# A change to a kernel

A Trainium2 kernel in raw Bass. Each change is traced through the code before it is run; then its result is given, and at the end why.

## The inputs

From the reference program:

~~~python
D_MODEL = 1024
BATCH = 1
SEQ = 512
DEPTH = 1
D_RNN = D_MODEL
RNN_HEADS = 8
RNN_HEAD_DIM = D_RNN // RNN_HEADS
RNN_CONV_WIDTH = 4
RGLRU_C = 8.0
D_CONV = D_MODEL
CONF_KERNEL = 31
D_FF = ((8 * D_MODEL // 3 + 127) // 128) * 128
N_BRANCH = 2
N_SUBLAYER = 3
FFN_RES_WEIGHT = 0.5
DEEPNORM_ALPHA = (2.0 * DEPTH) ** 0.25
DEEPNORM_BETA = (8.0 * DEPTH) ** -0.25
LN_EPS = 1e-5
IN_SPLITS = (D_RNN, 2 * D_RNN, 2 * D_RNN + 2 * D_CONV, 2 * D_RNN + 2 * D_CONV + D_MODEL)
D_IN = 2 * D_RNN + 2 * D_CONV + N_BRANCH * D_MODEL
_first_inputs = first_inputs
_narrow_inputs = first_inputs
MEM_LEN = 256
EPS = 1e-6
ROPE_BASE = 10000.0
RET_HEADS = 8
RET_QK_WIDTH = D_MODEL // 2
RET_V_WIDTH = D_MODEL
RET_DK = RET_QK_WIDTH // RET_HEADS
RET_DV = RET_V_WIDTH // RET_HEADS
CHUNK = 128
S5_WIDTH = D_MODEL
S5_GROUP = 16
S5_GROUPS = S5_WIDTH // S5_GROUP
S5_STATE = 64
D_MIX = RET_V_WIDTH + S5_WIDTH
IN_COLS = 2 * RET_QK_WIDTH + 2 * RET_V_WIDTH + 2 * S5_WIDTH
XA_HEADS = 4
def setup_inputs(seed=0):
    out = dict(first_inputs(seed))
    for name, value in second_inputs(seed + 1).items():
        if name != "x":
            out[name + "_2"] = value
    return out
def setup_inputs(seed=0):
    import zlib
    import numpy as np
    out = dict(_drawn_inputs(seed))
    spreads = {}
    factors = {'norm1_g_2': 8.0,
     'ret_gn_g_2': 8.0,
     's5_a_re_2': 64.0,
     's5_a_im_2': 64.0,
     's5_log_dt_2': 64.0,
     's5_b_re_2': 64.0,
     's5_b_im_2': 64.0,
     's5_c_re_2': 64.0,
     's5_c_im_2': 64.0,
     's5_d_2': 2.868,
     's5_glu_w_2': 8.0,
     's5_glu_b_2': 64.0,
     'norm2_g_2': 8.0,
     'norm_mem_g_2': 8.0,
     'norm_f_g_2': 8.72}
    for name, (base, spread) in spreads.items():
        noise = np.random.default_rng([zlib.crc32(name.encode()), seed]).standard_normal(out[name].shape)
        drawn = base * np.exp(spread * noise) if base else spread * noise
        out[name] = __import__('jax').numpy.asarray(drawn.astype(out[name].dtype))
    for name, factor in factors.items():
        out[name] = (out[name] * factor).astype(out[name].dtype)
    return out
~~~

## The kernel

This version passes the check below. Parts that the changes do not touch are left out, as marked.

~~~python
from contextlib import ExitStack
import numpy as np
import concourse.bass as bass
from concourse import mybir
F32 = mybir.dt.float32
F32R = mybir.dt.float32r
I32 = mybir.dt.int32
ACT = mybir.ActivationFunctionType
ALU = mybir.AluOpType
AX = mybir.AxisListType
P = 128
D = 1024
KT = D // P
# ... lines 14 to 17 left out
CH = 2048
# ... lines 19 to 26 left out
DK = 64
# ... lines 28 to 46 left out
CB, UB, CN = {}, {}, {}
_c, _u = 0, 1
for _name, _n, _uses in PHASES:
    CB[_name], UB[_name], CN[_name] = _c, _u, _n
# ... lines 51 to 53 left out
PGROUPS = [
# ... lines 55 to 63 left out
for _g, _rows in enumerate(PGROUPS):
    _at = _g * P
    for _name, _n in _rows:
        COL[_name] = _at
        _at += _n
# ... lines 69 to 74 stand in the diff
    with ctx:
        BASE = 16512
        def at(name, kb, shape, dt=F32):
            return nc.alloc_sbuf_tensor_at(name, shape, dt, offset=BASE + int(kb * 1024))
        WRAW = at("w_raw", 0, [P, 2, CH])
        WHI = at("w_hi", 16, [P, 2, CH], F32R)
        WLO = at("w_lo", 32, [P, 2, CH], F32R)
        X = at("x_res", 48, [P, KT, L])
        UH = at("u_hi", 64, [P, KT, L], F32R)
        UL = at("u_lo", 80, [P, KT, L], F32R)
        H0 = 96
# ... lines 86 to 89 left out
        GLU = at("glu", H0, [P, KT, L + GPAD])
        HB = at("conv_out", H0 + 17, [P, KT, L])
        WRI = at("rglru_w", H0 + 66, [P, 2 * KT, P])
        XC = at("xr_conv", H0 + 33, [P, KT, L])
        XR = at("xr_pad", H0 + 49, [P, KT, L + 8])
# ... lines 95 to 99 left out
        YA = at("ya", H0 + 33, [P, KT, L])
        STG = at("stage4k", H0 + 81, [P, 2, L])
        IT = at("rnn_i", H0 + 81, [P, 2, L])
# ... lines 103 to 109 stand in the diff
        SGB = at("sig_gate_b", T0, [P, KT, L])
        UT = at("u_f32", T0, [P, 2, L])
        SQ = at("squares", T0 + 4, [P, 2, L])
        RT = at("root", T0 + 8, [P, L])
        RSTD = at("rstd", T0 + 10, [P, L])
# ... lines 115 to 183 left out
        IDENT = at("ident", S0, [P, P])
        ONES = at("ones_d", S0 + 0.5, [P, P])
        PR = at("param_cols", S0 + 1, [P, 5 * P])
        MOD = at("mod_cols", S0 + 3.5, [P, ADA_ALL])
        MODX = at("mod_derived", S0 + 3.8125, [P, 6 * KT])
        SC = at("silu_c", S0 + 4.0, [P, KT])
        LAM = at("lam_cols", S0 + 4.0625, [P, 8, KT])
        ONE1 = at("ones_col", S0 + 4.375, [P, 8])
        EPSC = at("eps_cols", S0 + 4.4375, [P, 8])
        ACC = at("ada_acc", S0 + 4.5, [P, 4, P])
        ONEH = at("ones_head", S0 + 4.5, [P, P])
        CONSTC = at("const_cols", S0 + 6.5, [P, 32])
        PS = ctx.enter_context(nc.psum_tensor("ps", [P, 8, 512], F32))
        MODP = PS[:, 4, 0:ADA_ALL]
        sga_dram = nc.dram_tensor("sga_scratch", (P, KT, L), F32, kind="Internal").ap()
        sgb_dram = nc.dram_tensor("sgb_scratch", (P, KT, L), F32, kind="Internal").ap()
        u_dram = nc.dram_tensor("u_scratch", (KT * P, TC * NC_), F32, kind="Internal").ap()
# ... lines 201 to 208 stand in the diff
                 "rnn_sqrt yh_ready yl_ready sgb_store sgb_load sga_load conf_silu ch_ready cl_ready "
                 "yb_sum mg_hi mg_lo out_done lam_step conv31 conv31p s5_load s5_pow_load s5_expand s5_t "
                 "s5_col s5_step s5_act c_t ct_ready u_store u_load w_ready wt_t wt_ready kv_mm k_ready "
# ... lines 212 to 215 left out
                 "s_sum p_scaled p_t pt_ready o_mm oa_ready oh ol yo_ready out_t or_ready out_store "
                 "consts_load dec_load0 dec_load1 s5_ranged s5_pows").split()
# ... lines 218 to 223 stand in the diff
        col = lambda name, f: PR[:, COL[name] + f:COL[name] + f + 1]
        block = ctx.enter_context(nc.Block())
# ... lines 226 to 247 stand in the diff
                    v = I[name]
                    src = v.rearrange("k (t p) -> (k t) p", p=P) if n != 8 or len(v.shape) == 2 else row(v)
                    rows(g, r0, src, n)
                    r0 += n
# ... lines 252 to 254 left out
            def load(s_, k, n_lo, src, first=False):
                if not first:
                    sp.wait_ge(s["w_lo"], n_lo)
                sp.dma_start(WRAW[:, s_, 0:src.shape[1] * src.shape[2]].rearrange("p (k n) -> p k n", n=src.shape[2]),
                             src).then_inc(w_load[s_], 16)
            def stream(ph, srcs, its=None, after=None):
                b, m = CB[ph], len(srcs)
                its = its or CN[ph] // m
                with sp.Fori(0, its) as i:
                    for j, src in enumerate(srcs):
                        load(j % 2, None, b + m * i + (j - 1), src(i))
                    if after:
                        after(i)
            def cols8(w, c0, step):
                return lambda i: wk8(w)[:, :, bass.ds(c0 + i * step, 256)]
            def ffn(ph, wg, wu, first=False):
                srcs = [cols8(wg, 0, 256), cols8(wu, 0, 256)]
                if not first:
# ... lines 273 to 306 stand in the diff
            sp.dma_start(WRI[:, KT:2 * KT], I["rglru_w_i"].rearrange("h d e -> d h e")).then_inc(s["wri_load"], 16)
            simple("gr", I["w_in"], D)
            simple("gb", I["w_in"], 5 * D)
            simple("ga", I["w_in"], 4 * D)
# ... lines 311 to 314 left out
            down("down2", I["ffn2_w_down"])
            simple("u", I["w_in_2"], 3 * D)
            simple("v", I["w_in_2"], D)
            simple("gs5", I["w_in_2"], 4 * D)
# ... lines 319 to 323 left out
            stream("wout_s", [lambda i: wk8(I["w_out_2"][:, D:2 * D])[:, :, bass.ds(i * 512, 256)],
                              lambda i: wk8(I["w_out_2"][:, D:2 * D])[:, :, bass.ds(i * 512 + 256, 256)]])
# ... lines 326 to 329 left out
            for t in range(TT):
                sp.wait_ge(s["or_ready"], t + 1)
                sp.dma_start(out[0, t * P:(t + 1) * P, :], OR[:, t]).then_inc(s["out_store"], 16)
            sp.wait_ge(s["out_store"], 16 * TT)
        @block.gpsimd
        def _(pool):
            nc.gpsimd.memset(ONES[:], 1.0 / D).then_inc(s["ones_ready"], 1)
# ... lines 337 to 360 stand in the diff
            for f in range(POOL_CONV):
                pool.wait_ge(s["free0"], UB["conf"] + f // 2 + 1)
                if f == 0:
                    pool.wait_ge(s["pads_ready"], 1)
                for k in range(CONV_C):
                    src = GLU[:, f, k + 2:k + 2 + L]
                    w = col("conf_dw_w_a", 8 * k + f)
                    n = (2 * CONV_C - 1) * f + 2 * k
                    if k == 0:
                        nc.gpsimd.tensor_scalar(HB[:, f], src, w, col("conf_dw_b", f), ALU.mult, ALU.add).then_inc(s["conv31p"], 1)
                        continue
                    pool.wait_ge(s["conv31p"], n - 1)
                    nc.gpsimd.tensor_scalar(TAP[:], src, w, None, ALU.mult).then_inc(s["conv31p"], 1)
                    pool.wait_ge(s["conv31p"], n)
                    nc.gpsimd.tensor_tensor(HB[:, f], HB[:, f], TAP[:], ALU.add).then_inc(s["conv31p"], 1)
            pool.wait_ge(s["mm"], CB["u"])
# ... lines 377 to 384 left out
            pool.dma_start(DB[:].rearrange("p g e -> p (g e)"), I["s5_d_2"].to_broadcast([P, D])).then_inc(s["s5_pow_load"], 16)
            nc.gpsimd.memset(VS[:, :, :, 0:1], 0.0).then_inc(s["ones_ready"], 1)
            nc.gpsimd.memset(ONEH[:], 1.0 / P).then_inc(s["ones_ready"], 1)
            pool.wait_ge(s["ul_ready"], 32)
            pool.dma_start(POSI[:], I["positions_2"].to_broadcast([P, L])).then_inc(s["rope_load"], 16)
# ... lines 390 to 393 left out
            pool.wait_ge(s["free1"], UB["u"] + 2)
            pool.wait_ge(s["free0"], UB["u"] + 2)
# ... lines 396 to 431 left out
        def _(act):
            A = nc.scalar.activation
            def hi(slot, half, n):
                act.wait_ge(w_load[slot], 16 * (half + 1))
                act.wait_ge(s["mm"], n - 1)
                A(WHI[:, slot], WRAW[:, slot], ACT.Copy).then_inc(s["w_hi"], 1)
# ... lines 438 to 440 left out
            def ln_modulate_hi(n_xn, name, scale, shift, n_y):
                for f in range(KT + 1):
# ... lines 443 to 445 left out
                    if f:
                        act.wait_ge(s["y_ready"], n_y + f)
                        A(UH[:, f - 1], X[:, f - 1], ACT.Identity, scale=scale(f - 1), bias=shift(f - 1)).then_inc(s["uh_ready"], 1)
            def modulate_hi(call, scale, shift, src=X, ready=None):
                for f in range(KT):
                    if ready:
                        act.wait_ge(ready[0], ready[1] + f + 1)
                    A(UH[:, f], src[:, f], ACT.Identity, scale=scale(f), bias=shift(f)).then_inc(s["uh_ready"], 1)
            ncall = [0]
            def norm(ready, src=X, eps=0):
                c = ncall[0]
                ncall[0] += 1
                for f in range(KT):
# ... lines 459 to 461 left out
                    A(SQ[:, f % 2], src[:, f], ACT.Square).then_inc(s["sq_ready"], 1)
# ... lines 463 to 466 left out
            act.wait_ge(s["param_t"], 1)
            A(PR[:, 0:PROWS[0]], PS[:, 5, 0:PROWS[0]], ACT.Copy).then_inc(s["c_cols"], 1)
            act.wait_ge(s["c_cols"], 1)
            A(SC[:], PR[:, COL["c"]:COL["c"] + 8], ACT.Silu).then_inc(s["silu_c"], 1)
            A(EPSC[:, 2:3], PR[:, 0:1], ACT.Copy).then_inc(s["free0"], 1)
# ... lines 472 to 484 stand in the diff
                    act.wait_ge(s["mm"], CB[ph] + 2 * i + 1)
                    act.wait_ge(s["free1"], UB[ph] + i)
                    A(SIL[:], PS[:, 0:2], ACT.Silu).then_inc(s["free0"], 1)
                    hi_step(ph, i, 2, 1)
                    act.wait_ge(s["free1"], UB[ph] + i + 1)
                    A(HH[:, bass.ds(2 * i, 2)], HF[:], ACT.Copy).then_inc(s["hid_hi"], 1)
            def split_only(ph, m, its):
# ... lines 492 to 499 stand in the diff
            split_only("down1", 4, 4)
            norm(lambda f: (s["xc_ready"], 0 + f + 1), X)
            ln_modulate_hi(0, "ln1", lambda f: MODX[:, 16 + f:17 + f], lambda f: MOD[:, SH2 + f:SH2 + f + 1], 0)
            with act.Fori(0, 4) as i:
                hi_step("conf", i, 2, 0)
                hi_step("conf", i, 2, 1)
                act.wait_ge(s["mm"], CB["conf"] + 2 * i + 2)
                act.wait_ge(s["free0"], UB["conf"] + i)
                A(STG[:], PS[:, 2:4], ACT.Sigmoid).then_inc(s["free1"], 1)
            act.wait_ge(s["pads_ready"], 2)
            with act.Fori(0, 2) as i:
                for j in range(2):
                    hi_step("xr", i, 2, j)
                    act.wait_ge(s["mm"], CB["xr"] + 2 * i + j + 1)
                    A(XR[:, bass.ds(4 * i + 2 * j, 2), 8:8 + L], PS[:, 2 * j:2 * j + 2], ACT.Copy).then_inc(free[j], 1)
            with act.Fori(0, 2) as i:
                for j in range(2):
                    hi_step("gr", i, 2, j)
                    act.wait_ge(s["mm"], CB["gr"] + 2 * i + j + 1)
                    A(G[:, bass.ds(4 * i + 2 * j, 2)], PS[:, 2 * j:2 * j + 2], ACT.Gelu_apprx_tanh).then_inc(free[j], 1)
# ... lines 520 to 739 left out
            for t in range(TT):
                act.wait_ge(s["out_t"], t + 1)
                A(OR[:, t], PS[:, 4 + 2 * (t % 2):6 + 2 * (t % 2)].rearrange("p b n -> p (b n)"), ACT.Copy).then_inc(s["or_ready"], 1)
        @block.vector
        def _(dve):
            V = nc.vector
            def lo(slot, n):
                dve.wait_ge(s["w_hi"], n + 1)
                V.tensor_tensor(WLO[:, slot], WRAW[:, slot], WHI[:, slot].bitcast(F32), ALU.subtract).then_inc(s["w_lo"], 1)
            def lo_step(ph, i, m, j):
                lo(j % 2, CB[ph] + m * i + (j + 2))
            def modulate_lo(call, scale, shift, ready=None, src=X):
                for f in range(KT + 1):
                    n = 8 * call + f
                    if f < KT:
                        if ready:
                            dve.wait_ge(ready[0], ready[1] + f + 1)
                        if n >= 2:
                            dve.wait_ge(s["ul_ready"], n - 1)
                        V.tensor_scalar(UT[:, f % 2], src[:, f], scale(f), shift(f), ALU.mult, ALU.add).then_inc(s["ut_ready"], 1)
                    if f:
                        dve.wait_ge(s["ut_ready"], n)
                        dve.wait_ge(s["uh_ready"], n)
                        V.tensor_tensor(UL[:, f - 1], UT[:, (f - 1) % 2], UH[:, f - 1].bitcast(F32), ALU.subtract).then_inc(s["ul_ready"], 1)
            ncall = [0]
            def norm(src, centered):
                c = ncall[0]
                ncall[0] += 1
                if centered:
                    dve.wait_ge(s["mean_done"], c + 1)
                    for f in range(KT):
                        V.tensor_tensor(src[:, f], src[:, f], PS[:, 6], ALU.subtract).then_inc(s["xc_ready"], 1)
                dve.wait_ge(s["root_ready"], c + 1)
                V.reciprocal(RSTD[:], RT[:]).then_inc(s["rstd_ready"], 1)
                dve.wait_ge(s["rstd_ready"], c + 1)
                for f in range(KT):
# ... lines 776 to 814 stand in the diff
                ins.then_inc(s["lam_step"], 1)
                dve.wait_ge(s["lam_step"], step[0])
            dve.wait_ge(s["param_cols"], 4)
            lam = PR[:, COL["rglru_lambda"]:COL["rglru_lambda"] + 8]
# ... lines 819 to 829 left out
                chain(V.scalar_tensor_tensor(out=p, in0=p, scalar=1.0 / n, in1=z2, op0=ALU.add, op1=ALU.mult))
            chain(V.scalar_tensor_tensor(out=p, in0=p, scalar=1.0, in1=z, op0=ALU.add, op1=ALU.mult))
# ... lines 832 to 840 stand in the diff
                    V.tensor_tensor(HF[:], SIL[:], PS[:, 2:4], ALU.mult).then_inc(s["free1"], 1)
# ... lines 842 to 847 stand in the diff
                dve.wait_ge(free[slot], k)
# ... lines 849 to 873 stand in the diff
            norm(X, True)
            modulate_lo(1, lambda f: MODX[:, 16 + f:17 + f], lambda f: MOD[:, SH2 + f:SH2 + f + 1],
                        ready=(s["y_ready"], 0))
            taps = [(f, k) for f in range(POOL_CONV, KT) for k in range(CONV_C)]
            done = [0]
            def conv_taps(n):
                for f, k in taps[done[0]:done[0] + n]:
                    src = GLU[:, f, k + 2:k + 2 + L]
                    w = col("conf_dw_w_a", 8 * k + f)
                    if k == 0:
                        dve.wait_ge(s["free0"], UB["conf"] + f // 2 + 1)
                        ins = V.tensor_scalar(HB[:, f], src, w, col("conf_dw_b", f), ALU.mult, ALU.add)
                    else:
                        dve.wait_ge(s["conv31"], done[0])
# ... lines 888 to 891 left out
            for i in range(4):
                lo_step("conf", i, 2, 0)
                lo_step("conf", i, 2, 1)
                dve.wait_ge(s["free1"], UB["conf"] + i + 1)
# ... lines 896 to 898 left out
            with dve.Fori(0, 2) as i:
                for j in range(2):
                    lo_step("xr", i, 2, j)
                    dve.wait_ge(free[j], UB["xr"] + i + 1)
                    for k in range(CONV_R):
                        for t in range(2):
                            f = 4 * i + (2 * j + t)
                            src = XR[:, bass.ds(f, 1), 5 + k:5 + k + L]
                            dst = XC[:, bass.ds(f, 1)]
# ... lines 908 to 1014 left out
            def rms(n0, g, between=None):
# ... lines 1016 to 1022 left out
                def scaled(f):
                    dve.wait_ge(s["ul_ready"], n0 + f - 1)
                    V.tensor_tensor(UT[:, f % 2], X[:, f], RSTD[:], ALU.mult).then_inc(s["xn_ready"], 1)
                scaled(0)
                for f in range(KT):
# ... lines 1028 to 1031 left out
                    V.scalar_tensor_tensor(out=UL[:, f], in0=UT[:, f % 2], scalar=col(g, f), in1=UH[:, f].bitcast(F32),
                                           op0=ALU.mult, op1=ALU.subtract).then_inc(s["ul_ready"], 1)
            dve.wait_ge(s["s5_load"], 80)
            for a in range(2):
                V.tensor_copy(SROW[64:96, 64 * a:64 * a + 64], SLD[64:96, a:a + 1].to_broadcast([32, 64])).then_inc(s["s5_expand"], 1)
            for t in range(2):
                V.tensor_copy(CDUP[:, t], CRAW[:, t][:, :, None, :].to_broadcast([P, KT, 2, NS])).then_inc(s["s5_expand"], 1)
            rms(24, "norm1_g_2")
# ... lines 1040 to 1046 stand in the diff
            issue(V.tensor_tensor(SX[:, 2], AI, SX[:, 0], ALU.mult))
            settle()
            issue(V.tensor_scalar(SX[:, 3], SX[:, 1], 0.5, None, ALU.min))
            issue(V.tensor_scalar(SX[:, 4], SX[:, 1], 0.5, None, ALU.max))
            def reduced(dst, src, turns, issue, settle):
                issue(V.tensor_scalar(turns, src, 1.0 / TWO_PI, ROUND, ALU.mult, ALU.add))
# ... lines 1053 to 1055 left out
                at_ = src
                for part in TWO_PI_PARTS:
                    issue(V.scalar_tensor_tensor(out=dst, in0=turns, scalar=-part, in1=at_, op0=ALU.mult, op1=ALU.add))
                    settle()
                    at_ = dst
# ... lines 1061 to 1328 left out
        def _(pe):
            M = nc.tensor.matmul
            def gemm_chunk(ph, i, j, hi_, lo_, n=L, ready=None):
                pe.wait_ge(s["w_lo"], CB[ph] + 2 * i + (j + 1))
                pe.wait_ge(free[j], UB[ph] + i)
                for t in range(2):
                    q = 0
                    for k in range(KT):
                        if ready and j == 0 and t == 0:
                            pe.wait_ge(*ready(k))
                        for w, a in ((WHI, hi_), (WHI, lo_), (WLO, hi_)):
                            at_ = 256 * k + P * t
# ... lines 1341 to 1343 left out
                ins.then_inc(s["mm"], 1)
# ... lines 1345 to 1348 left out
            def gemm_down(ph, call, ada_its=0):
                for first, last in ((0, ada_its), (ada_its, 4)):
                    if first == last:
                        continue
                    with pe.Fori(first, last) as i:
                        for j in range(4):
                            pe.wait_ge(s["w_lo"], CB[ph] + 4 * i + (j + 1))
                            if j % 2 == 0:
                                pe.wait_ge(free[j // 2], UB[ph] + i)
                            pe.wait_ge(s["hid_lo"], 11 * call + (6, 11)[j % 2])
                            for kk in range(11):
                                k = 11 * (j % 2) + kk
                                for q, (w, a) in enumerate(((WHI, HH), (WHI, HL), (WLO, HH))):
                                    ins = M(PS[:, 2 * (j // 2)], w[:, j % 2, P * kk:P * kk + P], a[:, k],
# ... lines 1363 to 1371 stand in the diff
                ncall[0] += 1
                if centered:
                    pe.wait_ge(*ready)
                    for k in range(KT):
                        ins = M(PS[:, 6], ONES[:], src[:, k], start=(k == 0), stop=(k == KT - 1))
                    ins.then_inc(s["mean_done"], 1)
# ... lines 1378 to 1390 stand in the diff
                    pe.wait_ge(s["x_ready"], f - 1)
# ... lines 1392 to 1437 stand in the diff
            gemm("conf", 4, UH, UL, ready=lambda k: (s["ul_ready"], 8 + k + 1))
            gemm("xr", 2, UH, UL)
            gemm("gr", 2, UH, UL)
            pe.wait_ge(s["wri_load"], 32)
            pe.wait_ge(s["conv4"], 4 * KT)
            for f in range(KT):
# ... lines 1444 to 1446 left out
                M(PS[:, 4 + 2 * (f % 2)], WRI[:, f], XC[:, f], start=True, stop=True)
                M(PS[:, 5 + 2 * (f % 2)], WRI[:, KT + f], XC[:, f], start=True, stop=True).then_inc(s["ri_mm"], 1)
# ... lines 1449 to 1462 left out
            T(PS[:, 5, 0:96], SROW[0:96], IDENT[0:96, 0:96]).then_inc(s["s5_t"], 1)
# ... lines 1464 to 1471 left out
            for b in range(4):
# ... lines 1473 to 1485 left out
                for g in range(16):
                    r, half = g // 2, slice(64 * (g % 2), 64 * (g % 2) + 64)
# ... lines 1488 to 1490 left out
                for g in range(16):
                    r, half = g // 2, slice(64 * (g % 2), 64 * (g % 2) + 64)
# ... lines 1493 to 1511 left out
            def scores(h):
                half = slice(64 * (h % 2), 64 * (h % 2) + 64)
# ... lines 1514 to 1547 left out
            for b in range(4):
# ... lines 1549 to 1558 left out
                for r in range(8):
                    for t in range(2):
                        for a in range(2):
                            half = slice(64 * a, 64 * a + 64)
# ... lines 1563 to 1628 left out
def constants():
    half = DK // 2
# ... lines 1631 to 1654 left out
~~~

## The check

Each version is built for the chip and then run in the instruction-level simulator with its race detector on. The run must end, and the outputs must be finite and agree with the reference within bounds. A version can fail by a data race, a semaphore race, a deadlock, NaN or inf, wrong values, a read of memory that it has not written, or a refusal by the build. The simulator fills memory that was never written with NaN and refuses most reads of bytes that still belong to an earlier tile.

## Change 1, to the kernel above

~~~diff
--- before.py
+++ after.py
@@ -69,6 +69,7 @@
 PROWS = [sum(n for _, n in g) for g in PGROUPS]
 SH1, SC1, G1, SH2, SC2, G2, SH3, SC3, G3 = (8 * i for i in range(9))
 ADA_FIRST = 16
+ADA_GROUPS = 14
 ADA_ALL = 72
 def build_program(nc, I, out):
     ctx = ExitStack()
@@ -103,7 +104,9 @@
         T0 = 184
         SIL = at("silu_gate", T0, [P, 2, L])
         HF = at("hid_f32", T0 + 4, [P, 2, L])
-        ADRAW = at("ada_raw", T0 + 8, [P, 2, KT, P])
+        ADRAW = at("ada_raw", T0 + 8, [P, 2, 2, 512])
+        ADI = at("ada_first", H0 + 20, [P, 2, KT, D])
+        ACCI = at("ada_first_acc", T0 + 8, [P, 2, D])
         PST = at("param_rows", H0 + 16, [P, 5, P])
         G = at("gelu_gate", T0, [P, KT, L])
         SGA = at("sig_gate_a", T0, [P, KT, L])
@@ -201,8 +204,8 @@
         y_dram = nc.dram_tensor("y_scratch", (KT * P, TC * NC_), F32, kind="Internal").ap()
         k_dram = nc.dram_tensor("kernel_scratch", (P, GROUPS, GP), F32, kind="Internal").ap()
         sgs_dram = nc.dram_tensor("sgs_scratch", (P, KT, L), F32, kind="Internal").ap()
-        names = ("param_load x_load ident_load ones_ready param_t param_cols silu_c c_cols ada_load0 "
-                 "ada_load1 ada_step ada_acc mod_col mod_ready modx_ready x_t x_ready w_load0 w_load1 "
+        names = ("param_load x_load ones_ready param_t param_cols silu_c c_cols ada_load0 "
+                 "ada_load1 ada_sc ada_sc_last ada_sh ada_sh_last ada_step mod_col mod_ready modx_ready x_t x_ready w_load0 w_load1 "
                  "w_hi w_lo mm free0 free1 uh_ready ut_ready ul_ready hid_hi hid_lo down_t mean_done "
                  "xc_ready sq_ready sq_used root_ready rstd_ready xn_ready y_ready pads_ready conv4 "
                  "wri_load ri_mm r_ready i_ready t_ready ix_ready a_exp rnn_d bt_step scan_done yf_ready "
@@ -218,6 +221,7 @@
         s = {n: ctx.enter_context(nc.semaphore(n)) for n in names}
         w_load = (s["w_load0"], s["w_load1"])
         ada_load = (s["ada_load0"], s["ada_load1"])
+        ada_first = ((s["ada_sc"], s["ada_sc_last"]), (s["ada_sh"], s["ada_sh_last"]))
         mb_load = (s["mb_load0"], s["mb_load1"])
         free = (s["free0"], s["free1"])
         wk8 = lambda w: (w if len(w.shape) == 2 else w[0]).rearrange("(k p) n -> p k n", p=P)
@@ -226,22 +230,18 @@
         @block.sync
         def _(sp):
             def rows(g, r0, src, n):
-                sp.dma_start(PST[r0:r0 + n, g, :], src).then_inc(s["param_load"], 16)
+                sp.dma_start(PST[r0:r0 + n, g, :], src).then_inc(s["param_load" if g else "consts_load"], 16)
             row = lambda v: v.rearrange("(r p) -> r p", p=P)
-            sp.dma_start(IDENT[:], I["const_ident"]).then_inc(s["ident_load"], 16)
+            sp.dma_start(IDENT[:], I["const_ident"]).then_inc(s["consts_load"], 16)
             sp.dma_start(CONSTC[:], I["const_cols"]).then_inc(s["consts_load"], 16)
             rows(0, 0, row(I["ada_b"]), 72)
             rows(0, 72, I["c"].rearrange("a (r p) -> (a r) p", p=P), 8)
-            def ada_chunk(s_, k, c0, first=False):
-                if not first:
-                    sp.wait_ge(s["ada_acc"], k)
-                sp.dma_start(ADRAW[:, s_], wk8(I["ada_w"])[:, :, bass.ds(c0, P)]).then_inc(ada_load[s_], 16)
-            ada_chunk(0, 0, 0, True)
-            ada_chunk(1, 0, P, True)
+            def ada_slices(part):
+                for q in range(4):
+                    sp.dma_start(ADI[:, part, 2 * q:2 * q + 2],
+                                 wk8(I["ada_w"])[:, 2 * q:2 * q + 2, (1 - part) * D:(2 - part) * D]).then_inc(ada_first[part][q // 3], 16)
+            ada_slices(0)
             sp.dma_start(XN[:], I["x"][0].rearrange("(t p) d -> p t d", p=P)).then_inc(s["x_load"], 16)
-            with sp.Fori(1, ADA_FIRST // 2) as i:
-                for s_ in range(2):
-                    ada_chunk(s_, 2 * i + (s_ - 1), (2 * i + s_) * P)
             for g, vecs in enumerate(PGROUPS[1:3], 1):
                 r0 = 0
                 for name, n in vecs:
@@ -273,34 +273,23 @@
                     stream(ph, srcs)
                     return
                 load(0, None, 0, wk8(wg)[:, :, 0:256], True)
+                ada_slices(1)
                 load(1, None, 0, wk8(wu)[:, :, 0:256], True)
-                def ada2(i, j):
-                    for q in (2 * j, 2 * j + 1):
-                        ada_chunk(q % 2, ADA_FIRST + 4 * i + (q - 1), (ADA_FIRST + 4 * i + q) * P)
-                ada2(0, 0)
-                ada2(0, 1)
                 with sp.Fori(1, CN[ph] // 2) as i:
                     for j in range(2):
                         load(j, None, 2 * i + (j - 1), srcs[j](i))
-                        ada2(i, j)
-            def down(ph, w, ada=0):
+            def down(ph, w):
                 def half(j):
                     return lambda i: wk8(w)[:, (j % 2) * 11:(j % 2) * 11 + 11, bass.ds((2 * i + j // 2) * P, P)]
                 b = CB[ph]
                 srcs = [half(j) for j in range(4)]
-                a0 = ADA_FIRST + 44
-                for lo, hi, with_ada in ((0, ada, True), (ada, 4, False)):
-                    if lo == hi:
-                        continue
-                    with sp.Fori(lo, hi) as i:
-                        for j in range(4):
-                            load(j % 2, None, b + 4 * i + (j - 1), srcs[j](i))
-                            if with_ada:
-                                ada_chunk(j % 2, a0 + 4 * i + (j - 1), (a0 + 4 * i + j) * P)
+                with sp.Fori(0, 4) as i:
+                    for j in range(4):
+                        load(j % 2, None, b + 4 * i + (j - 1), srcs[j](i))
             def simple(ph, w, c0=0):
                 stream(ph, [cols8(w, c0, 512), cols8(w, c0 + 256, 512)])
             ffn("ffn1", I["ffn1_w_gate"], I["ffn1_w_up"], True)
-            down("down1", I["ffn1_w_down"], 3)
+            down("down1", I["ffn1_w_down"])
             stream("conf", [cols8(I["w_in"], 2 * D, 256), cols8(I["w_in"], 3 * D, 256)])
             simple("xr", I["w_in"], 0)
             sp.dma_start(WRI[:, 0:KT], I["rglru_w_r"].rearrange("h d e -> d h e")).then_inc(s["wri_load"], 16)
@@ -337,24 +326,16 @@
             nc.gpsimd.memset(ONE1[:], 1.0).then_inc(s["ones_ready"], 1)
             nc.gpsimd.memset(EPSC[:, 0:1], LN_EPS).then_inc(s["ones_ready"], 1)
             nc.gpsimd.memset(EPSC[:, 1:2], EPS).then_inc(s["ones_ready"], 1)
-            def ada_accumulate(n, half, j, slot4):
-                raw = ADRAW[:, j]
-                pool.wait_ge(ada_load[j], 16 * (half + 1))
-                nc.gpsimd.tensor_tensor(raw, raw, SC[:, :, None].to_broadcast([P, KT, P]), ALU.mult).then_inc(s["ada_step"], 1)
-                pool.wait_ge(s["ada_step"], 3 * n + 1)
-                nc.gpsimd.tensor_tensor(raw[:, 0:4], raw[:, 0:4], raw[:, 4:8], ALU.add).then_inc(s["ada_step"], 1)
-                pool.wait_ge(s["ada_step"], 3 * n + 2)
-                nc.gpsimd.tensor_tensor(raw[:, 0:2], raw[:, 0:2], raw[:, 2:4], ALU.add).then_inc(s["ada_step"], 1)
-                pool.wait_ge(s["ada_step"], 3 * n + 3)
-                pool.wait_ge(s["mod_col"], n - 3)
-                nc.gpsimd.tensor_tensor(ACC[:, slot4], raw[:, 0], raw[:, 1], ALU.add).then_inc(s["ada_acc"], 1)
-            pool.wait_ge(s["ada_acc"], ADA_FIRST)
-            with pool.Fori(0, 11) as i:
-                for j in range(4):
-                    ada_accumulate(ADA_FIRST + 4 * i + j, ADA_FIRST // 2 + 2 * i + j // 2, j % 2, j)
-            with pool.Fori(0, 3) as i:
-                for j in range(4):
-                    ada_accumulate(ADA_FIRST + 44 + 4 * i + j, ADA_FIRST // 2 + 22 + 2 * i + j // 2, j % 2, j)
+            def ada_group(i, first=False):
+                for q in range(4):
+                    if not (first and q < 2):
+                        pool.wait_ge(s["ada_step"], ADA_FIRST + 8 * i + 2 * (q - 1))
+                    pool.dma_start(ADRAW[:, q % 2], wk8(I["ada_w"])[:, 2 * q:2 * q + 2, bass.ds(2 * D + 512 * i, 512)]
+                                   ).then_inc(ada_load[q % 2], 16)
+            pool.wait_ge(s["mod_col"], ADA_FIRST)
+            ada_group(0, True)
+            with pool.Fori(1, ADA_GROUPS) as i:
+                ada_group(i)
             pool.wait_ge(s["mm"], CB["conf"])
             nc.gpsimd.memset(GLU[:, :, 0:GPAD], 0.0).then_inc(s["pads_ready"], 1)
             nc.gpsimd.memset(XR[:, :, 0:8], 0.0).then_inc(s["pads_ready"], 1)
@@ -472,13 +453,13 @@
             for f in range(KT):
                 act.wait_ge(s["x_t"], f + 1)
                 A(X[:, f], PS[:, 6 + f % 2], ACT.Copy).then_inc(s["x_ready"], 1)
-            for slot in range(2):
+            for g in range(1, 5):
+                act.wait_ge(s["param_t"], g + 1)
+                src = PS[:, 5, g * P:g * P + PROWS[g]] if g < 4 else PS[:, 4, 384:384 + PROWS[g]]
+                A(PR[:, g * P:g * P + PROWS[g]], src, ACT.Copy).then_inc(s["param_cols"], 1)
+            def first_hi(slot):
                 act.wait_ge(w_load[slot], 16)
                 A(WHI[:, slot], WRAW[:, slot], ACT.Copy).then_inc(s["w_hi"], 1)
-            for g in range(1, 5):
-                act.wait_ge(s["param_t"], 5)
-                src = PS[:, 5, g * P:g * P + PROWS[g]] if g < 4 else PS[:, 0, 0:PROWS[g]]
-                A(PR[:, g * P:g * P + PROWS[g]], src, ACT.Copy).then_inc(s["param_cols"], 1)
             def ffn_act(ph, call):
                 with act.Fori(0, 11) as i:
                     hi_step(ph, i, 2, 0)
@@ -492,8 +473,11 @@
                 with act.Fori(0, its) as i:
                     for j in range(m):
                         hi_step(ph, i, m, j)
+            first_hi(0)
             act.wait_ge(s["modx_ready"], 1)
+            act.wait_ge(s["mod_ready"], 2)
             modulate_hi(0, lambda f: MODX[:, f:f + 1], lambda f: MOD[:, SH1 + f:SH1 + f + 1])
+            first_hi(1)
             act.wait_ge(s["lam_step"], 2)
             A(LAM[:, 2], LAM[:, 1], ACT.Exp).then_inc(s["lam_step"], 1)
             ffn_act("ffn1", 0)
@@ -776,39 +760,52 @@
                     V.tensor_tensor(src[:, f], src[:, f], RSTD[:], ALU.mult).then_inc(s["xn_ready"], 1)
             V.memset(EPSC[:, 3:4], 0.0).then_inc(s["free1"], 1)
             dve.wait_ge(s["silu_c"], 1)
-            def ada_accumulate(n, half, j, slot4, wait_acc):
-                raw = ADRAW[:, j]
-                dve.wait_ge(ada_load[j], 16 * (half + 1))
-                V.tensor_tensor(raw, raw, SC[:, :, None].to_broadcast([P, KT, P]), ALU.mult).then_inc(s["ada_step"], 1)
-                dve.wait_ge(s["ada_step"], 3 * n + 1)
-                V.tensor_tensor(raw[:, 0:4], raw[:, 0:4], raw[:, 4:8], ALU.add).then_inc(s["ada_step"], 1)
-                dve.wait_ge(s["ada_step"], 3 * n + 2)
-                V.tensor_tensor(raw[:, 0:2], raw[:, 0:2], raw[:, 2:4], ALU.add).then_inc(s["ada_step"], 1)
-                dve.wait_ge(s["ada_step"], 3 * n + 3)
-                if wait_acc:
-                    dve.wait_ge(s["mod_col"], n - 3)
-                V.tensor_tensor(ACC[:, slot4], raw[:, 0], raw[:, 1], ALU.add).then_inc(s["ada_acc"], 1)
-            for j in range(4):
-                ada_accumulate(j, j // 2, j % 2, j, False)
-            with dve.Fori(1, ADA_FIRST // 4) as i:
-                for j in range(4):
-                    ada_accumulate(4 * i + j, 2 * i + j // 2, j % 2, j, True)
-            for slot in range(2):
-                lo(slot, slot)
-            def mod_cols(a, b):
-                dve.wait_ge(s["mod_col"], b)
+            def ada_first_part(part):
+                for k in range(KT):
+                    if k == 0:
+                        dve.wait_ge(ada_first[part][0], 48)
+                    elif k == 6:
+                        dve.wait_ge(ada_first[part][1], 16)
+                    if k == 0:
+                        ins = V.tensor_scalar(ACCI[:, part], ADI[:, part, k], SC[:, k:k + 1], None, ALU.mult)
+                    else:
+                        dve.wait_ge(s["ada_step"], 8 * part + k)
+                        ins = V.scalar_tensor_tensor(out=ACCI[:, part], in0=ADI[:, part, k], scalar=SC[:, k:k + 1],
+                                                     in1=ACCI[:, part], op0=ALU.mult, op1=ALU.add)
+                    ins.then_inc(s["ada_step"], 1)
+            def ada_chunk(i, q):
+                acc = ACC[:].rearrange("p a b -> p (a b)")
+                dve.wait_ge(ada_load[q % 2], 16 * (2 * i + (q // 2 + 1)))
+                for kk in range(2):
+                    k = 2 * q + kk
+                    if k == 0:
+                        dve.wait_ge(s["mod_col"], ADA_FIRST + 4 * i)
+                        ins = V.tensor_scalar(acc, ADRAW[:, q % 2, kk], SC[:, k:k + 1], None, ALU.mult)
+                    else:
+                        dve.wait_ge(s["ada_step"], 8 * i + (ADA_FIRST + k))
+                        ins = V.scalar_tensor_tensor(out=acc, in0=ADRAW[:, q % 2, kk], scalar=SC[:, k:k + 1],
+                                                     in1=acc, op0=ALU.mult, op1=ALU.add)
+                    ins.then_inc(s["ada_step"], 1)
+            def mod_cols(a, b, done=None):
+                dve.wait_ge(s["mod_col"], done or b)
                 V.tensor_tensor(MOD[:, a:b], MODP[:, a:b], PR[:, COL["ada_b"] + a:COL["ada_b"] + b],
                                 ALU.add).then_inc(s["mod_ready"], 1)
             def derived(at_, col0, half):
                 m = (0.5, 0.5) if half else (1.0, 1.0)
                 return V.tensor_scalar(MODX[:, at_:at_ + 8], MOD[:, col0:col0 + 8], m[0], m[1], ALU.mult, ALU.add)
             dve.wait_ge(s["c_cols"], 1)
-            mod_cols(0, 16)
+            ada_first_part(0)
+            mod_cols(8, 16, 8)
             dve.wait_ge(s["mod_ready"], 1)
             derived(0, SC1, False).then_inc(s["modx_ready"], 1)
+            lo(0, 0)
+            ada_first_part(1)
+            mod_cols(0, 8, 16)
+            dve.wait_ge(s["mod_ready"], 2)
             dve.wait_ge(s["modx_ready"], 1)
             dve.wait_ge(s["x_ready"], 8)
             modulate_lo(0, lambda f: MODX[:, f:f + 1], lambda f: MOD[:, SH1 + f:SH1 + f + 1])
+            lo(1, 1)
             step = [0]
             def chain(ins):
                 step[0] += 1
@@ -832,9 +829,12 @@
             chain(V.tensor_scalar(LAM[:, 0], LAM[:, 0], 0.0, 8.0, ALU.max, ALU.mult))
             chain(V.scalar_tensor_tensor(out=LAM[:, 6], in0=p, scalar=16.0, in1=LAM[:, 0], op0=ALU.mult, op1=ALU.add))
             chain(V.tensor_scalar(LAM[:, 7], LAM[:, 6], -1.0, None, ALU.mult))
-            def ffn_dve(ph, call):
+            def ffn_dve(ph, call, with_ada=False):
                 with dve.Fori(0, 11) as i:
                     lo_step(ph, i, 2, 0)
+                    if with_ada:
+                        ada_chunk(i, 0)
+                        ada_chunk(i, 1)
                     lo_step(ph, i, 2, 1)
                     dve.wait_ge(s["mm"], CB[ph] + 2 * i + 2)
                     dve.wait_ge(s["free0"], UB[ph] + i + 1)
@@ -842,6 +842,9 @@
                     dve.wait_ge(s["hid_hi"], 11 * call + i + 1)
                     V.tensor_tensor(HL[:, bass.ds(2 * i, 2)], HF[:], HH[:, bass.ds(2 * i, 2)].bitcast(F32),
                                     ALU.subtract).then_inc(s["hid_lo"], 1)
+                    if with_ada:
+                        ada_chunk(i, 2)
+                        ada_chunk(i, 3)
                     dve.wait_ge(s["hid_lo"], 11 * call + i + 1)
             def residual(bank, f, g, slot, k):
                 V.tensor_scalar(UT[:, slot], PS[:, bank], g, None, ALU.mult).then_inc(free[slot], 1)
@@ -849,25 +852,31 @@
                 xf = X[:, bass.ds(f, 1)]
                 V.scalar_tensor_tensor(out=xf, in0=xf, scalar=ALPHA, in1=UT[:, slot:slot + 1], op0=ALU.mult,
                                        op1=ALU.add).then_inc(s["out_done"], 1)
-            def down_dve(ph, call, modx):
-                with dve.Fori(0, 4) as i:
-                    for j in range(4):
-                        lo_step(ph, i, 4, j)
-                        if j % 2:
-                            t = j // 2
-                            dve.wait_ge(s["mm"], CB[ph] + 4 * i + (j + 1))
-                            residual(2 * t, 2 * i + t, MODX[:, bass.ds(2 * i + (modx + t), 1)], t, UB[ph] + i + 1)
-                            dve.wait_ge(s["out_done"], 8 * call + 2 * i + (t + 1))
-            ffn_dve("ffn1", 0)
+            def down_dve(ph, call, modx, ada_its=0):
+                for first, last in ((0, ada_its), (ada_its, 4)):
+                    if first == last:
+                        continue
+                    with dve.Fori(first, last) as i:
+                        for j in range(4):
+                            lo_step(ph, i, 4, j)
+                            if first < ada_its:
+                                for q in ((0,), (1,), (2, 3), ())[j]:
+                                    ada_chunk(i + 11, q)
+                            if j % 2:
+                                t = j // 2
+                                dve.wait_ge(s["mm"], CB[ph] + 4 * i + (j + 1))
+                                residual(2 * t, 2 * i + t, MODX[:, bass.ds(2 * i + (modx + t), 1)], t, UB[ph] + i + 1)
+                                dve.wait_ge(s["out_done"], 8 * call + 2 * i + (t + 1))
+            ffn_dve("ffn1", 0, True)
             mod_cols(16, 60)
-            dve.wait_ge(s["mod_ready"], 2)
+            dve.wait_ge(s["mod_ready"], 3)
             derived(8, G1, True).then_inc(s["modx_ready"], 1)
             derived(16, SC2, False).then_inc(s["modx_ready"], 1)
             derived(24, G2, False).then_inc(s["modx_ready"], 1)
             dve.wait_ge(s["modx_ready"], 4)
-            down_dve("down1", 0, 8)
+            down_dve("down1", 0, 8, 3)
             mod_cols(60, 72)
-            dve.wait_ge(s["mod_ready"], 3)
+            dve.wait_ge(s["mod_ready"], 4)
             derived(32, SC3, False).then_inc(s["modx_ready"], 1)
             derived(40, G3, True).then_inc(s["modx_ready"], 1)
             dve.wait_ge(s["modx_ready"], 6)
@@ -1040,7 +1049,7 @@
             issue, settle = chain(s["s5_step"])
             AR, AI = SCOL[:, 0:32], SCOL[:, 32:64]
             dve.wait_ge(s["s5_pow_load"], 48)
-            dve.wait_ge(s["consts_load"], 16)
+            dve.wait_ge(s["consts_load"], 64)
             issue(V.tensor_tensor(DB[:], DB[:], CONSTC[:, None, GP:2 * GP].to_broadcast([P, GROUPS, GP]), ALU.mult))
             dve.wait_ge(s["s5_act"], 1)
             issue(V.tensor_tensor(SX[:, 1], AR, SX[:, 0], ALU.mult))
@@ -1363,9 +1372,8 @@
                                             start=(k == 0 and q == 0), stop=(k == FT - 1 and q == 2))
                             ins.then_inc(s["mm"], 1)
                         if first < ada_its:
-                            pe.wait_ge(s["mod_ready"], 2)
-                            for j in range(4):
-                                mod_column(j, ADA_FIRST + 44 + 4 * i + j, 4 * i + (ADA_FIRST + 44 + j))
+                            pe.wait_ge(s["mod_ready"], 3)
+                            mod_group(i + 11)
             ncall = [0]
             def norm(src, ready, centered=True):
                 c = ncall[0]
@@ -1378,13 +1386,21 @@
                 for k in range(KT):
                     pe.wait_ge(s["sq_ready"], 8 * c + k + 1)
                     M(PS[:, 7], ONES[:], SQ[:, k % 2], start=(k == 0), stop=(k == KT - 1)).then_inc(s["sq_used"], 1)
-            def mod_column(j, n, idx):
-                pe.wait_ge(s["ada_acc"], n + 1)
-                M(MODP[:, bass.ds(idx, 1)] if not isinstance(idx, int) else MODP[:, idx:idx + 1],
-                  ACC[:, j], ONE1[:, 0:1], start=True, stop=True).then_inc(s["mod_col"], 1)
-            pe.wait_ge(s["ident_load"], 16)
-            pe.wait_ge(s["param_load"], 32)
+            def mod_first(part):
+                pe.wait_ge(s["ada_step"], 8 * part + 8)
+                for j in range(8):
+                    c = 8 * (1 - part) + j
+                    M(MODP[:, c:c + 1], ACCI[:, part, j * P:(j + 1) * P], ONE1[:, 0:1], start=True, stop=True).then_inc(s["mod_col"], 1)
+            def mod_group(i):
+                pe.wait_ge(s["ada_step"], 8 * i + (ADA_FIRST + 8))
+                for j in range(4):
+                    M(MODP[:, bass.ds(4 * i + (ADA_FIRST + j), 1)] if not isinstance(i, int) else
+                      MODP[:, 4 * i + ADA_FIRST + j:4 * i + ADA_FIRST + j + 1],
+                      ACC[:, j], ONE1[:, 0:1], start=True, stop=True).then_inc(s["mod_col"], 1)
+            pe.wait_ge(s["consts_load"], 64)
             nc.tensor.transpose(PS[:, 5, 0:PROWS[0]], PST[0:PROWS[0], 0], IDENT[0:PROWS[0], 0:PROWS[0]]).then_inc(s["param_t"], 1)
+            pe.wait_ge(s["ones_ready"], 4)
+            mod_first(0)
             pe.wait_ge(s["x_load"], 16)
             for f in range(KT):
                 if f >= 2:
@@ -1392,46 +1408,45 @@
                 for t in range(TT):
                     ins = nc.tensor.transpose(PS[:, 6 + f % 2, t * P:(t + 1) * P], XN[:, t, f * P:(f + 1) * P], IDENT[:])
                 ins.then_inc(s["x_t"], 1)
-            pe.wait_ge(s["ones_ready"], 4)
-            for j in range(4):
-                mod_column(j, j, j)
-            with pe.Fori(1, ADA_FIRST // 4) as i:
-                for j in range(4):
-                    mod_column(j, 4 * i + j, 4 * i + j)
-            nload = 2
             for g in range(1, 5):
-                nload += len(PGROUPS[g])
-                pe.wait_ge(s["param_load"], 16 * nload if g == 4 else 16 * (2 + 13 + 7 + 2))
+                pe.wait_ge(s["param_load"], 16 * sum(len(v) for v in PGROUPS[1:]))
                 n = PROWS[g]
-                dst = PS[:, 5, g * P:g * P + n] if g < 4 else PS[:, 0, 0:n]
+                dst = PS[:, 5, g * P:g * P + n] if g < 4 else PS[:, 4, 384:384 + n]
                 nc.tensor.transpose(dst, PST[0:n, g], IDENT[0:n, 0:n]).then_inc(s["param_t"], 1)
+            mod_first(1)
             def ffn_pe(ph, with_ada, n_ul):
-                def body(i, first):
-                    for j in range(2):
-                        pe.wait_ge(s["w_lo"], CB[ph] + 2 * i + (j + 1))
-                        pe.wait_ge(free[j], UB[ph] + i)
+                def first_chunk():
+                    pe.wait_ge(s["w_lo"], CB[ph] + 1)
+                    pe.wait_ge(free[0], UB[ph])
+                    for k in range(KT):
+                        pe.wait_ge(s["ul_ready"], n_ul + k + 1)
                         for t in range(2):
-                            q = 0
-                            for k in range(KT):
-                                if j == 0 and t == 0:
-                                    pe.wait_ge(s["ul_ready"], n_ul + k + 1)
-                                for w, a in ((WHI, UH), (WHI, UL), (WLO, UH)):
-                                    at_ = 256 * k + P * t
-                                    ins = M(PS[:, 2 * j + t], w[:, j, at_:at_ + P], a[:, k],
-                                            start=(q == 0), stop=(q == 3 * KT - 1))
-                                    q += 1
-                        ins.then_inc(s["mm"], 1)
-                        for q in (2 * j - 2, 2 * j - 1):
-                            if with_ada and not (first and j == 0):
-                                mod_column(q % 4, ADA_FIRST + 4 * i + q, 4 * i + (ADA_FIRST + q))
+                            for q, (w, a) in enumerate(((WHI, UH), (WHI, UL), (WLO, UH))):
+                                at_ = 256 * k + P * t
+                                ins = M(PS[:, t], w[:, 0, at_:at_ + P], a[:, k],
+                                        start=(k == 0 and q == 0), stop=(k == KT - 1 and q == 2))
+                    ins.then_inc(s["mm"], 1)
+                def chunk(i, j):
+                    pe.wait_ge(s["w_lo"], CB[ph] + 2 * i + (j + 1))
+                    pe.wait_ge(free[j], UB[ph] + i)
+                    for t in range(2):
+                        q = 0
+                        for k in range(KT):
+                            for w, a in ((WHI, UH), (WHI, UL), (WLO, UH)):
+                                at_ = 256 * k + P * t
+                                ins = M(PS[:, 2 * j + t], w[:, j, at_:at_ + P], a[:, k],
+                                        start=(q == 0), stop=(q == 3 * KT - 1))
+                                q += 1
+                    ins.then_inc(s["mm"], 1)
+                first_chunk()
+                chunk(0, 1)
+                with pe.Fori(1, 11) as i:
+                    chunk(i, 0)
+                    if with_ada:
+                        mod_group(i - 1)
+                    chunk(i, 1)
                 if with_ada:
-                    body(0, True)
-                with pe.Fori(1 if with_ada else 0, 11) as i:
-                    body(i, False)
-                if with_ada:
-                    for q in (2, 3):
-                        mod_column(q, ADA_FIRST + 40 + q, ADA_FIRST + 40 + q)
-            pe.wait_ge(s["param_cols"], 4)
+                    mod_group(10)
             ffn_pe("ffn1", True, 0)
             gemm_down("down1", 0, 3)
             norm(X, (s["out_done"], 8))
~~~

### Trace

1. The diff, hunk by hunk.
 - Constants: `ADA_GROUPS = 14`.
 - SBUF: `ADRAW` becomes [P,2,2,512]; `ADI` is added at H0+20 and `ACCI` at T0+8.
 - Semaphores: `ident_load` and `ada_acc` go; four `ada_sc`/`ada_sh` names arrive; group 0 rows, IDENT and CONSTC share `consts_load`.
 - Sync: `ada_slices` replaces `ada_chunk`.
 - Pool: issues the later ada DMAs and does no ada arithmetic.
 - ACT: per-group `param_t` waits; group 4 read from bank 4; `first_hi` split around modulate.
 - DVE: `ada_first_part`, `ada_chunk`, `mod_cols` with `done`.
 - PE: `mod_first`, `mod_group`, group 4 transposed into bank 4, `param_cols` wait removed, k-outer `first_chunk`.

2. Space. `ADI` is 2·8·1024·4 = 64 KiB, from 116 to 180 KiB. `PST` is at 112 to 114.5. `ACCI` and `ADRAW` are 8 KiB each at 192 to 200. Does the DMA into `ADRAW` overwrite `ACCI` early? Pool waits `mod_col` ≥ 16, which counts the 8+8 `mod_first` matmuls, the last readers of `ACCI`. That wait orders it.

3. Does HH or HL overwrite `ADI` before it is read? DVE reads all of `ADI` before its first `HF` write, and ACT writes HH only after `free1` ≥ UB+i+1 from that write. The order holds.

4. First ada loads. `q // 3` sends q=0,1,2 to the first semaphore (48) and q=3 to the second (16). DVE waits 48 at k=0 and 16 at k=6, and q=3 carries k=6,7. Both are full totals, so no partial-count ambiguity. The accumulation on `ACCI` waits `ada_step` ≥ 8·part+k each time, which covers the same-engine hazard.

5. Later groups. For group 0, q=2 waits `ada_step` ≥ 18 (k=0,1 consumed) and q=3 waits 20. For group 1, q=0 waits 16+8−2 = 22, after k=5 of group 0, the last read of slot 0. For group 13 it is 118, against a final 16+112 = 128. DVE waits 16·(2i+q//2+1): group 0 q=2 needs 32 on slot 0, its second load. One load per slot is in flight. The columns total 16+56 = 72.

6. Deadlock. PE trip i does `chunk(i,0)`, `mod_group(i-1)`, `chunk(i,1)`. `mod_group(0)` needs `ada_step` ≥ 24, given at the end of DVE trip 0. DVE `ada_chunk(1,0)` needs `mod_col` ≥ 20 from that group, and `chunk(1,0)` needs w_lo 3, given in DVE trip 0. Middle trip 5 has the same shape. After the loop `mod_group(10)` brings `mod_col` to 60. In down, `ada_chunk(11,0)` needs 60; trip 2 needs 68, given by `mod_group(12)` after trip 1. No cycle appears.

7. Startup order. DVE `lo(0,0)` needs w_hi 1 from `first_hi(0)`, which ACT does after the parameter copies; these need only PE transposes before `mod_first(1)`. ACT modulate then waits `mod_ready` ≥ 2, from DVE after `mod_first(1)`. No circular wait is found.

8. Shared `consts_load`. IDENT, CONSTC and two group 0 rows give 64. PE and DVE both wait 64, the total. Left-out waits on it are not judged. `param_load` is waited at its remaining total.

9. Bank 5. Old ACT waited `param_t` ≥ 5 for each of groups 1 to 4, so all transposes were done before any of these reads. New text: `act.wait_ge(s["param_t"], g + 1)`. After the group 1 transpose `param_t` is 2 and ACT may read `PS[:, 5, 128:...]`. PE meanwhile goes straight to group 2, `dst = PS[:, 5, g * P:g * P + n]`, columns 256 on in the same 2 KiB bank. Is there a wait between? The only PE wait in the loop is `param_load`, with the same value each trip, so it holds nothing on trips 2 and 3. Columns are disjoint, but both accesses span all 128 partitions. The Trainium skill's PSUM page states that a TensorE write and a ScalarE read of one bank and quadrant at once collide even at disjoint columns. The ACT copy of group 1 and the PE writes of groups 2 and 3 are unordered. ACT's copy of the last X block may delay its read, but that is timing: `x_ready` 8 is not awaited by the group transposes.

10. Bank 4. Group 4 lands in `PS[:, 4, 384:...]`, the bank of `MODP`. DVE reads `MODP[:, 8:16]` once `mod_col` ≥ 8. PE after `mod_first(0)` does x transposes, waiting only on ACT and DMAs, then writes group 4 into bank 4. Nothing PE waits for follows that DVE read (`mod_ready` is not waited for here). A second unordered pair in one bank.

11. Bank 4 again: ACT reads group 4 after `param_t` ≥ 5, while PE goes on to `mod_first(1)`, which waits only `ada_step` ≥ 16 from DVE. DVE reaches 16 after `lo(0,0)`, whose wait is `w_hi` ≥ 1. `first_hi(0)` is after the group 4 copy on ACT, a strict FIFO, and `ada_first_part(1)` follows `lo(0,0)` on DVE. This pair therefore is ordered through w_hi, and so is the later DVE read of `MODP[:, 0:8]`.

12. Other PE places. The removed `param_cols` wait guarded bank 0, which no longer holds parameters. `first_chunk` interleaves banks 0 and 1, each opening its own group at k=0, q=0; zero regions are per bank, so the sums survive. In down, PE waits `mod_ready` ≥ 3 before writing bank 4 again, a guard of disjoint columns of that bank against the DVE read.

13. Weighing. Counts, values and slot reuse close. What stays open includes bank 5 (ACT copy of group 1 against the PE transposes of groups 2 and 3) and bank 4 (DVE `MODP` read against the group 4 transpose). Both are same-bank pairs without an order, at startup, before any output. Whether they overlap in time is uncertain, and the columns are disjoint. The forecast is a race report on a PSUM bank, bank 5 most likely.

Verdict before the run: it fails with a data race (chance of passing: 39 in 100).

### Result

The version failed with a data race.

~~~text
PsumBankConflict: PSUM bank conflict (core 0): PE WRITE(ps) and the earlier DVE READ(ps) both use PSUM bank 4, partitions 0-31, and nothing orders them: the earlier instruction is DVE instruction #10 and engine PE is only synchronized with DVE instructions through #9.
Prior Instruction I-2981 : DVE TensorTensor wait:S[mod_col]>=8 out=[dt.float32@mod_cols_157_set+8:[[72, 128], [1, 8]]] in=[dt.float32@ps_set+2056:[[4096, 128], [1, 8]], dt.float32@param_cols_156_set+8:[[640, 128], [1, 8]]] op=AluOpType.add  update:S[mod_ready]++1
Current Instruction I-5889 :  PE Matmult wait:S[param_load]>=352 out=[dt.float32@ps_set+2432:[[4096, 128], [1, 120]]] in=[dt.float32@ident_154_set:[[128, 120], [1, 120]], dt.float32@param_rows_76_set+512:[[640, 120], [1, 128]]] start_tensor_calc=True stop_tensor_calc=True is_transpose=True tile_size=(128, 128) tile_position=(0, 0)  update:S[param_t]++1
~~~

## Trying a fix

Step 10 found it: DVE instruction #10 is `mod_cols(8, 16, 8)`, and the PE instruction waiting for `param_load` 352 is the group 4 transpose. PE must wait for `mod_ready` 1 there. Step 9's bank 5 pair is the same slip, so ACT waits for all five transposes.

~~~diff
--- before.py
+++ after.py
@@ -455,5 +455,5 @@
                 A(X[:, f], PS[:, 6 + f % 2], ACT.Copy).then_inc(s["x_ready"], 1)
             for g in range(1, 5):
-                act.wait_ge(s["param_t"], g + 1)
+                act.wait_ge(s["param_t"], 5)
                 src = PS[:, 5, g * P:g * P + PROWS[g]] if g < 4 else PS[:, 4, 384:384 + PROWS[g]]
                 A(PR[:, g * P:g * P + PROWS[g]], src, ACT.Copy).then_inc(s["param_cols"], 1)
@@ -1412,4 +1412,6 @@
                 pe.wait_ge(s["param_load"], 16 * sum(len(v) for v in PGROUPS[1:]))
                 n = PROWS[g]
+                if g == 4:
+                    pe.wait_ge(s["mod_ready"], 1)
                 dst = PS[:, 5, g * P:g * P + n] if g < 4 else PS[:, 4, 384:384 + n]
                 nc.tensor.transpose(dst, PST[0:n, g], IDENT[0:n, 0:n]).then_inc(s["param_t"], 1)
~~~

The DVE read raises `mod_ready` to 1, so the group 4 transpose now follows it, and ACT reads banks 5 and 4 only after the fifth transpose. The new waits close no cycle: DVE's read needs only `mod_col` 8 and `c_cols`, both earlier. The main risk is a later fault hidden by this early stop, such as an overlap with a buffer in a left-out line. Chance of passing: 80 in 100.

The patched version passed the check.

The run confirms that the patched version passes; it was not run on a chip. The `mod_ready` wait cures the reported pair. The `param_t` wait was not tested alone; it gives up the per-group copies, and bank 5 itself needs only 4. Two slips: "only after the fifth transpose" omits ACT's group 0 copy, made after `param_t` 1, and "needs only" omits earlier DVE waits, such as `silu_c`, all of which `mod_col` 8 implies.

## Why change 1 failed

The rule is in the message, and the Trainium skill's PSUM page agrees: a TensorE write and a VectorE read of one bank and quadrant collide even at disjoint columns. Before the change, group 4 went to bank 0, and PE's next write to `MODP`'s bank came after `ul_ready`, which follows `mod_ready`. A chip can raise `PSUM_COLLISION` and give the read wrong data when the two overlap in time.

The trace in hindsight. Step 10 decided it. Step 13's ranking, "bank 5 most likely", is false: the reported pair is in bank 4.

Step 9's bank 5 pair stands in the failing code. No run shows it reported, and the patched version lacks it because ACT there waits for all five transposes before copying group 1. Step 11's ordering through `w_hi` holds. Step 13's list of open pairs is too short: in the failing code ACT's read of group 4 and DVE's read of `MODP[:, 8:16]` also share bank 4 with no order between them, and by the Trainium skill's PSUM page two readers collide as well. The patch orders that pair too, since the fifth transpose, which ACT awaits, now follows `mod_ready` 1. The patched version's run reported nothing on the counts and deadlock doubts of steps 5 to 7. Step 8 left unprinted waits unjudged.

To carry over. When a change moves a PSUM write into another bank, or reads part of a bank earlier, list every engine's accesses to that whole bank and find the wait that orders each cross-engine pair that shares a 32-partition quadrant; disjoint columns do not separate them.
